# A change to a kernel

A Trainium2 kernel in Tile for eight cores. Each change is traced through the code before it is run; then its result is given, and at the end why.

## The inputs

From the reference program:

~~~python
D_MODEL = 1024
BATCH = 1
SEQ = 512
DEPTH = 2
N_MIXERS = 2
CHUNK = 128
GMLP_WIDTH = 2 * D_MODEL
GMLP_GROUPS = 8
GMLP_GROUP_DIM = GMLP_WIDTH // GMLP_GROUPS
FOX_HEAD_DIM = 64
FOX_HEADS = D_MODEL // FOX_HEAD_DIM
FOX_WIDTH = FOX_HEADS * FOX_HEAD_DIM
Q_BLOCK = 128
D_FF = 4 * D_MODEL
N_GMLP = (DEPTH + 1) // 2
N_FOX = DEPTH // 2
RMS_EPS = 1e-6
LN_EPS = 1e-5
kernel_name = "hybrid_gmlp_fox_sqrelu_trunk"
_drawn_inputs = setup_float32
def setup_float32(seed: int = 0) -> dict:
    key = jax.random.key(0)
    ks = jax.random.split(key, 20)
    f32 = jnp.float32
    D, E, G, W, H, Dh = D_MODEL, GMLP_WIDTH, GMLP_GROUPS, FOX_WIDTH, FOX_HEADS, FOX_HEAD_DIM
    nrm = lambda k, shape, s: jax.random.normal(k, shape, f32) * s
    x = nrm(ks[0], (BATCH, SEQ, D), 1.0)
    gmlp_w_in = nrm(ks[1], (N_GMLP, D, 2 * E), D ** -0.5)
    gmlp_ln_g = 1.0 + nrm(ks[2], (N_GMLP, E), 0.02)
    gmlp_ln_b = nrm(ks[3], (N_GMLP, E), 0.02)
    gmlp_w_s = nrm(ks[4], (N_GMLP, G, CHUNK, CHUNK), CHUNK ** -0.5)
    gmlp_b_s = 1.0 + nrm(ks[5], (N_GMLP, G, CHUNK), 0.1)
    gmlp_w_out = nrm(ks[6], (N_GMLP, E, D), E ** -0.5)
    fox_w_in = nrm(ks[7], (N_FOX, D, 4 * W + H), D ** -0.5)
    fox_b_f = jnp.linspace(0.0, 4.0, H, dtype=f32)[None, :] + nrm(ks[8], (N_FOX, H), 0.1)
    fox_q_g = 1.0 + nrm(ks[9], (N_FOX, Dh), 0.02)
    fox_k_g = 1.0 + nrm(ks[10], (N_FOX, Dh), 0.02)
    fox_w_out = nrm(ks[11], (N_FOX, W, D), W ** -0.5)
    mix_norm_g = 1.0 + nrm(ks[12], (DEPTH, D), 0.02)
    mlp_norm_g = 1.0 + nrm(ks[13], (DEPTH, D), 0.02)
    mlp_w1 = nrm(ks[14], (DEPTH, D, D_FF), D ** -0.5)
    mlp_w2 = nrm(ks[15], (DEPTH, D_FF, D), D_FF ** -0.5)
    return {"x": x, "gmlp_w_in": gmlp_w_in, "gmlp_ln_g": gmlp_ln_g, "gmlp_ln_b": gmlp_ln_b,
            "gmlp_w_s": gmlp_w_s, "gmlp_b_s": gmlp_b_s, "gmlp_w_out": gmlp_w_out,
            "fox_w_in": fox_w_in, "fox_b_f": fox_b_f, "fox_q_g": fox_q_g, "fox_k_g": fox_k_g,
            "fox_w_out": fox_w_out, "mix_norm_g": mix_norm_g, "mlp_norm_g": mlp_norm_g,
            "mlp_w1": mlp_w1, "mlp_w2": mlp_w2}
def setup_float32(seed=0):
    import zlib
    import numpy as np
    out = dict(_drawn_inputs(seed))
    spreads = {}
    factors = {'gmlp_ln_g': 6.803,
     'gmlp_ln_b': 7.147,
     'fox_q_g': 8.0,
     'fox_k_g': 8.0,
     'mix_norm_g': 3.215}
    for name, (base, spread) in spreads.items():
        noise = np.random.default_rng([zlib.crc32(name.encode()), seed]).standard_normal(out[name].shape)
        drawn = base * np.exp(spread * noise) if base else spread * noise
        out[name] = __import__('jax').numpy.asarray(drawn.astype(out[name].dtype))
    for name, factor in factors.items():
        out[name] = (out[name] * factor).astype(out[name].dtype)
    return out
def setup_inputs():
    return {k: jnp.asarray(v).astype(jnp.bfloat16) for k, v in setup_float32(0).items()}
~~~

## The kernel

This version passes the check below.

~~~python
from concourse import bass, mybir
BF = mybir.dt.bfloat16
F32 = mybir.dt.float32
ALU = mybir.AluOpType
ACTF = mybir.ActivationFunctionType
AX = mybir.AxisListType
GROUPS = [list(range(8))]
NCH = 4
I32 = mybir.dt.int32
ALL8 = ("core_a", "core_b", "hbm")
def input_shard_spec():
    return {
        "gmlp_ln_g": (None, ALL8),
        "gmlp_ln_b": (None, ALL8),
        "gmlp_w_s": (None, ALL8, None, None),
        "gmlp_b_s": (None, ALL8, None),
        "gmlp_w_out": (None, ALL8, None),
        "fox_b_f": (None, ALL8),
        "fox_w_out": (None, ALL8, None),
        "mlp_w1": (None, None, ALL8),
        "mlp_w2": (None, ALL8, None),
    }
ORDER = (
    "A.0.0 A.1.0 Aq.0.0 Ax.1.0 Aq.1.0 Ax.0.0 Aq.3.0 B.0.0 A.2.0 A.3.0 Lg.0.0 Ax.3.0 C1.0.0 Ax.2.0 B.1.0 "
    "L1a.0.0 CSP.0.0 Aq.2.0 C1.1.0 B.3.0 L1b.0.0 CST.0.0 C1b.0.0 C1b.1.0 B.2.0 L2a.0.0 C2.0.0 L2b.0.0 "
    "C2.1.0 C3.0.0 C3.1.0 C1.2.0 C1b.2.0 C1.3.0 C4.0.2 C2.2.0 C1b.3.0 C4.1.2 C2.3.0 C3.2.0 C3.3.0 R0.0.0 "
    "C4.2.2 R0.1.1 C4.3.0 R0.2.1 LFa.0.0 TB.0.0 S0.0.1 M1.0.0 LFb.0.0 S0.1.1 M1.1.0 M1.2.0 M2.0.2 LFo.0.0 "
    "R0.3.1 FWa.0.0 S0.2.1 M2.2.2 R1.0.3 FWb.0.2 M2.1.0 S0.3.1 S1.0.2 R1.2.3 M1.3.0 L3a.0.0 F1.0.0 "
    "F1a.0.0 F1b.0.0 Fb.0.0 Fv.0.0 Fq.0.0 S1.2.0 M2.3.2 R1.1.3 F1.2.0 F1a.2.0 Fc1.0.0 Fc2.0.0 F1b.2.0 "
    "Fb.2.0 Fv.2.0 Fc3.0.0 Fc1.2.0 Fq.2.0 R1.3.0 S1.1.1 F2.0.0 Fc2.2.0 F2.2.0 S1.3.2 Fd1.0.0 W3a.0.0 "
    "F1.1.0 Fd2.0.0 F1a.1.0 Fd3.0.0 F1b.1.0 L3b.0.0 Fb.1.0 Fd4.0.0 Fc1.1.0 Fc2.1.0 Fv.1.0 Fc3.2.0 Fc3.1.0 "
    "Fq.1.0 Fd1.1.0 Fd2.1.0 F1.3.0 F1a.3.0 Fd1.2.0 L4a.0.0 Fd3.1.0 F1b.3.0 Fd4.1.0 Fb.3.0 Fd2.2.0 Fv.3.0 "
    "Fd3.2.0 W3b.0.1 Fq.3.0 Fe.0.0 Fc1.3.0 F2.1.0 Fd4.2.0 Fc2.3.0 F31.0.0 Fc3.3.0 Fe.1.0 F30.0.0 F30.1.0 "
    "F31.1.0 Fe.2.0 Fd1.3.0 L4b.0.0 F4.0.0 Fd2.3.0 Fd3.3.0 F4.1.2 Fr1.1.0 Fr0.1.0 Fr1.0.0 Fr0.0.0 Fd4.3.0 "
    "F30.2.0 F5.1.0 F5.0.0 F31.2.0 F6.1.1 Fe.3.0 F2.3.0 F6.0.0 F7.1.1 F4.2.2 Fr0.2.0 Fr1.2.0 F7.0.1 "
    "F30.3.0 F31.3.0 F5.2.0 R2.1.1 F6.2.1 F4.3.2 Fr0.3.0 R2.0.3 Nr.1.0 F7.2.1 Fr1.3.1 S2.1.0 F5.3.0 "
    "N1.1.0 S2.0.2 F6.3.1 R2.2.3 N1.0.0 Nr.0.0 F7.3.3 Nq.1.0 N2.1.2 S2.2.2 Nq.0.0 R2.3.3 N1.2.0 N2.0.3 "
    "Nq.2.0 R3.1.1 S2.3.2 N1.3.0 N2.2.2 Nq.3.0 Nr.3.0 OUT.1.0 N2b.3.0 Nr.2.0 N2a.3.1 R3.0.1 R3.2.0 "
    "R3a.3.0 R3b.3.1 OUT.0.0 OUT.2.0 OUTb.3.0 OUTa.3.0 "
)
def kernel(tc, ins, outs):
    nc = tc.nc
    V, S, G, PE, SY = nc.vector, nc.scalar, nc.gpsimd, nc.tensor, nc.sync
    out = outs[0]
    with (
        tc.sbuf_pool(name="w", bufs=1) as wp,
        tc.sbuf_pool(name="rx", bufs=1) as rp,
        tc.sbuf_pool(name="act", bufs=2) as ap_,
        tc.psum_pool(name="pa", bufs=4) as pa,
        tc.psum_pool(name="pb", bufs=4) as pb,
        tc.manual_schedule(),
    ):
        uid = [0]
        def one(shape, dt, name):
            return wp.tile(shape, dt, name=name)
        def psa(shape, dt=F32):
            uid[0] += 1
            return pa.tile(shape, dt, name=f"pa{uid[0]}", tag="a")
        def psb(shape, dt=F32):
            uid[0] += 1
            return pb.tile(shape, dt, name=f"pb{uid[0]}", tag="b")
        def tmp(shape, dt, tag, bufs=2):
            uid[0] += 1
            return ap_.tile(shape, dt, name=f"{tag}{uid[0]}", tag=tag, bufs=bufs)
        mm = PE.matmul
        SYNC = mybir.DependencyInfo(mybir.DependencyClass.Sync, mybir.DependencyReason.DATA)
        xt = [one([128, 1024], BF, f"xt{c}") for c in range(NCH)]
        rows = one([128, 128], BF, "rows")
        warm = one([128, 2], F32, "warm")
        onesm = one([128, 128], BF, "onesm")
        V.memset(warm[:], 0.0)
        V.memset(onesm[:], 1.0 / 1024)
        gin = one([128, 8, 512], BF, "gin")
        gin_src = ins["gmlp_w_in"][0].rearrange("(k p) f -> p k f", p=128)
        SY.dma_start(out=xt[0][:], in_=ins["x"][0, 0:128, :])
        SY.dma_start(out=rows[0:16, :], in_=ins["mix_norm_g"].rearrange("i (k p) -> (i k) p", p=128))
        S.activation(warm[:, 1:2], warm[:, 0:1], ACTF.Gelu_apprx_tanh)
        SY.dma_start(out=xt[1][:], in_=ins["x"][0, 128:256, :])
        sp_pid = SY.partition_id()
        ac_pid = S.partition_id()
        for q, eng, pid in ((1, S, ac_pid), (0, SY, sp_pid)):
            ks = slice(4 * q, 4 * q + 4)
            for j in range(2):
                eng.dma_start(out=gin[:, ks, 256 * j : 256 * j + 256], in_=gin_src[:, ks, bass.ds(pid * 256 + 2048 * j, 256)])
        for c in range(2, NCH):
            SY.dma_start(out=xt[c][:], in_=ins["x"][0, 128 * c : 128 * c + 128, :])
        ws_raw = one([128, 128], BF, "ws_raw")
        SY.dma_start(out=ws_raw[:], in_=ins["gmlp_w_s"][0, 0])
        lng = one([128, 256], BF, "lng")
        lnb = one([128, 256], BF, "lnb")
        SY.dma_start(out=lng[:], in_=ins["gmlp_ln_g"][0].partition_broadcast(128))
        SY.dma_start(out=lnb[:], in_=ins["gmlp_ln_b"][0].partition_broadcast(128))
        SY.dma_start(out=rows[34:35, :], in_=ins["gmlp_b_s"][0])
        SY.dma_start(out=rows[16:32, :], in_=ins["mlp_norm_g"].rearrange("i (k p) -> (i k) p", p=128))
        for h in range(2):
            SY.dma_start(out=rows[32:33, 64 * h : 64 * h + 64], in_=ins["fox_q_g"][0:1, :])
            SY.dma_start(out=rows[33:34, 64 * h : 64 * h + 64], in_=ins["fox_k_g"][0:1, :])
        gout = one([128, 2, 1024], BF, "gout")
        gout_src = ins["gmlp_w_out"][0].rearrange("(k p) f -> p k f", p=128)
        w1 = [one([128, 8, 512], BF, f"w1_{i}") for i in range(2)]
        w2 = [one([128, 4, 1024], BF, f"w2_{i}") for i in range(2)]
        fw = one([128, 8, 514], BF, "fw")
        fout = one([128, 1024], BF, "fout")
        bf_bc = one([128, 2], BF, "bf_bc")
        bf_half = one([128, 2], F32, "bf_half")
        fsrc = ins["fox_w_in"][0].rearrange("(k p) f -> p k f", p=128)
        last = {}
        def act(*args, **kw):
            last["act"] = S.activation(*args, **kw)
            return last["act"]
        def ld(o, i):
            d = SY.dma_start(out=o, in_=i)
            if "act" in last:
                tc.add_manual_dep(d.ins, last["act"].ins.name, SYNC, reason="pace the weight loads")
        def load_gout(c):
            for q in range(2):
                ld(gout[:, q], gout_src[:, q])
        def load_w1(i, h):
            sa = ins["mlp_w1"][i].rearrange("(k p) f -> p k f", p=128)
            for q in (2 * h, 2 * h + 1):
                ld(w1[i][:, 2 * q : 2 * q + 2, :], sa[:, 2 * q : 2 * q + 2, :])
        def load_w2(i, h):
            sb = ins["mlp_w2"][i].rearrange("(k p) f -> p k f", p=128)
            for q in (2 * h, 2 * h + 1):
                ld(w2[i][:, q], sb[:, q])
        def load_fw(h):
            if h == 0:
                ld(fw[:, :, 256:258], fsrc[:, :, bass.ds(sp_pid * 2 + 4096, 2)])
            for k in (4 * h, 4 * h + 2):
                for j in range(4):
                    ld(fw[:, k : k + 2, 128 * j + j // 2 * 2 : 128 * j + j // 2 * 2 + 128], fsrc[:, k : k + 2, bass.ds(sp_pid * 128 + 1024 * j, 128)])
        def load_fo(c):
            ld(bf_bc[:], ins["fox_b_f"][0].partition_broadcast(128))
            ld(fout[:], ins["fox_w_out"][0])
        loads = dict(
            Lg=load_gout,
            L1a=lambda c: load_w1(0, 0),
            L1b=lambda c: load_w1(0, 1),
            L2a=lambda c: load_w2(0, 0),
            L2b=lambda c: load_w2(0, 1),
            LFa=lambda c: load_fw(0),
            LFb=lambda c: load_fw(1),
            LFo=load_fo,
            L3a=lambda c: load_w1(1, 0),
            L3b=lambda c: load_w1(1, 1),
            L4a=lambda c: load_w2(1, 0),
            L4b=lambda c: load_w2(1, 1),
        )
        ident = one([128, 128], BF, "ident")
        identf = one([128, 128], F32, "identf")
        trif = one([128, 128], F32, "trif")
        cmask = one([128, 128], BF, "cmask")
        mhalf = one([128, 8], F32, "mhalf")
        wsm = one([128, 128], BF, "wsm")
        qT = [one([128, 128], BF, f"qT{c}") for c in range(NCH)]
        G.memset(ident[:], 0.0)
        G.affine_select(out=ident[:], in_=ident[:], pattern=[[-1, 128]], compare_op=ALU.not_equal, fill=1.0, base=0, channel_multiplier=1)
        V.memset(trif[:], 2.0)
        V.memset(cmask[:], 0.0)
        V.memset(mhalf[:], -0.5)
        V.tensor_copy(identf[:], ident[:])
        G.affine_select(out=trif[:], in_=trif[:], pattern=[[1, 128]], compare_op=ALU.is_ge, fill=0.0, base=0, channel_multiplier=-1)
        G.affine_select(out=cmask[:], in_=cmask[:], pattern=[[-1, 128]], compare_op=ALU.is_ge, fill=-1e30, base=0, channel_multiplier=1)
        dv_pid = V.partition_id()
        def keep_warm(n):
            spin = psa([128, 128])
            for _ in range(n):
                PE.matmul(spin[:], onesm[:], onesm[:], start=True, stop=True)
        keep_warm(24)
        cols = one([128, 40], F32, "cols")
        gmix0 = cols[:, 0:8]
        gmix1 = cols[:, 8:16]
        gmlp0 = cols[:, 16:24]
        gmlp1 = cols[:, 24:32]
        qg, kg, bs = cols[:, 32:33], cols[:, 33:34], cols[:, 34:35]
        def bc(ap2, shape):
            return ap2.unsqueeze(2).to_broadcast(shape)
        def bcm(ap2, shape):
            return ap2.unsqueeze(1).to_broadcast(shape)
        rs = {}
        ag = {}
        for s in range(4):
            for c in range(NCH):
                if (s, c) != (3, NCH - 1):
                    rs[s, c] = rp.tile([128, 8, 128], BF, name=f"rs{s}_{c}")
                    ag[s, c] = rp.tile([128, 1024], BF, name=f"ag{s}_{c}")
        rsh = [rp.tile([128, 8, 64], BF, name=f"rsh{q}") for q in range(2)]
        agh = [rp.tile([128, 8, 64], BF, name=f"agh{q}") for q in range(2)]
        st = [rp.tile([128, 8, 6], F32, name=f"st{c}") for c in range(NCH)]
        mr = {(s, c): rp.tile([128, 128], F32, name=f"mr{s}_{c}") for s in (1, 2) for c in range(NCH)}
        souts = [t[:] for t in (*rs.values(), *ag.values(), *st, *mr.values(), *rsh, *agh)]
        nsem = 34 + 3 * NCH
        xo = [one([128, 8, 16], F32, f"xo{c}") for c in range(NCH)]
        z = [one([128, 512], BF, f"z{c}") for c in range(NCH)]
        vt = [one([128, 128], BF, f"vt{c}") for c in range(NCH)]
        kT = one([128, 512], BF, "kT")
        cbn = one([128, 2, 512], F32, "cbn")
        wsT = one([128, 128], BF, "wsT")
        with tc.collective(replica_groups=GROUPS, shared_outs=souts, sems=nsem) as cc:
            sems = iter(cc.sems)
            def bcast(dst, src, pat, kind):
                sem = next(sems)
                inc = cc.remote_dma_broadcast_einops(dst, src, remote_sem=sem, **{kind: pat})
                cc.wait_inc(sem, inc, acquire=[dst])
            live = {}
            def cp(eng, o, i, scale=None):
                if eng == "a":
                    act(o, i, ACTF.Copy, **({} if scale is None else {"scale": scale}))
                elif scale is None:
                    V.tensor_copy(o, i)
                else:
                    V.tensor_scalar(o, i, scale, None, ALU.mult)
            PAIR = ("av", "va", "aa", "vv")
            def A(c, v):
                if c == 0:
                    ct = psa([128, 16], BF)
                    PE.transpose(ct[:], rows[0:16, :], ident[0:16, 0:16])
                    V.tensor_copy(cols[:, 0:16], ct[:])
                xps = psa([128, 4, 128], BF), psb([128, 4, 128], BF)
                for k in range(8):
                    PE.transpose(xps[k // 4][:, k % 4, :], xt[c][:, 128 * k : 128 * k + 128], ident[:])
                hT = tmp([128, 8, 128], BF, "hT", 3)
                V.tensor_tensor(hT[:, 0:4], xps[0][:], bc(gmix0[:, 0:4], [128, 4, 128]), ALU.mult)
                act(hT[:, 4:8], xps[1][:], ACTF.Copy)
                live["hT", c] = hT, xps
                if c == 0:
                    keep_warm(12)
                    for k in range(4, 8):
                        V.tensor_scalar(gin[:, k], gin[:, k], gmix0[:, k : k + 1], None, ALU.mult)
            def Aq(c, v):
                sq = tmp([128, 8, 128], BF, "snd2", 2)
                rstd = tmp([128, 1], F32, "rstdx", 4)
                act(sq[:].rearrange("p a b -> p (a b)"), xt[c][:], ACTF.Square, scale=1.0 / 32, accum_out=rstd[:])
                V.tensor_scalar(rstd[:], rstd[:], 1e-6, None, ALU.add)
                G.tensor_tensor(rstd[:], rstd[:], mhalf[:, 0:1], ALU.pow)
                live["rstd", c] = rstd
            def Ax(c, v):
                for q in range(2):
                    V.tensor_copy(xo[c][:, 4 * q : 4 * q + 4], live["hT", c][1][q][:, :, bass.ds(dv_pid * 16, 16)])
            def B(c, v):
                hT, rstd = live["hT", c][0], live["rstd", c]
                uv = psa([128, 512])
                for k in (4, 5, 6, 7, 0, 1, 2, 3):
                    mm(uv[:], hT[:, k, :], gin[:, k, :], start=(k == 4), stop=(k == 3))
                act(z[c][:], uv[:], ACTF.Gelu_apprx_tanh, scale=rstd[:])
                bst = tmp([128, 6], F32, "bst", 4)
                V.bn_stats(bst[:], z[c][:, 256:512])
                bcast(st[c][:], bst[:], "R p f -> S p R f", "repeat")
            def CSP(c, v):
                G.affine_select(out=wsm[:], in_=ws_raw[:], pattern=[[-1, 128]], compare_op=ALU.is_ge, fill=0.0, base=0, channel_multiplier=1)
            def CST(c, v):
                ct3 = psa([128, 36], BF)
                PE.transpose(ct3[:, 0:35], rows[0:35, :], ident[0:35, 0:35])
                V.tensor_copy(cols[:, 16:35], ct3[:, 16:35])
                V.tensor_scalar(qg, qg, 0.125, None, ALU.mult)
                wps = psa([128, 128], BF)
                PE.transpose(wps[:], wsm[:], ident[:])
                V.tensor_copy(wsT[:], wps[:])
            def evac_a2a(s, c, pA, pB, v):
                snd = tmp([128, 8, 8, 16], BF, "snd", 3)
                sv = snd[:].rearrange("p s d t -> p d s t")
                cp(PAIR[v][0], sv[:, 0:4], pA[:].rearrange("p d (s t) -> p d s t", s=8))
                cp(PAIR[v][1], sv[:, 4:8], pB[:].rearrange("p d (s t) -> p d s t", s=8))
                bcast(rs[s, c][:], snd[:].rearrange("p s d t -> p s (d t)"), "R p S f -> S p R f", "rearrange")
            def reduce_rs(s, c, v):
                if v:
                    t1 = tmp([128, 4, 128], BF, "t1", 1)
                    V.tensor_tensor(t1[:], rs[s, c][:, 0:4], rs[s, c][:, 4:8], ALU.add)
                    t2 = tmp([128, 2, 128], BF, "t2", 1)
                    V.tensor_tensor(t2[:], t1[:, 0:2], t1[:, 2:4], ALU.add)
                    y = tmp([128, 8, 16], F32, "yv")
                    V.tensor_tensor(y[:].rearrange("p d t -> p (d t)"), t2[:, 0], t2[:, 1], ALU.add)
                    return y[:]
                yp = psa([128, 128])
                for r in range(8):
                    mm(yp[:], ident[:], rs[s, c][:, r, :], start=(r == 0), stop=(r == 7))
                return yp[:].rearrange("p (d t) -> p d t", d=8)
            def send_x(s, c, a, b, op=ALU.add):
                h = tmp([128, 16, 8], BF, "h", 4)
                V.tensor_tensor(h[:].rearrange("p t d -> p d t"), a, b, op)
                bcast(ag[s, c][:].rearrange("p (r f) -> p r f", r=8), h[:].rearrange("p t d -> p (t d)"), "R p f -> S p R f", "repeat")
                return h
            def send_ms(s, c, h, v):
                m = tmp([128, 16], F32, "msend", 4)
                if v == 2:
                    ss = psa([128, 16, 8])
                    mm(ss[:], onesm[:], h[:], start=True, stop=True)
                    V.tensor_reduce(m[:], ss[:], AX.X, ALU.add)
                else:
                    ss = psa([128, 16])
                    for k in range(8):
                        mm(ss[:], onesm[:], h[:, :, k], start=(k == 0), stop=(k == 7))
                    cp("av"[v], m[:], ss[:])
                bcast(mr[s, c][:].rearrange("p (r t) -> p r t", r=8), m[:], "R p f -> S p R f", "repeat")
            def mean_sq(dst, s, c):
                mm(dst, mr[s, c][0:1, :], identf[0:1, 0:1], start=True, stop=True)
            def rhs(s, c, k):
                return ag[s, c][:].rearrange("p (n d) -> p d n", d=8)[:, k]
            def C1(c, v):
                mv = tmp([128, 2], F32, "mv", 4)
                V.bn_aggr(mv[:], st[c][:].rearrange("p r f -> p (r f)"))
                rv = tmp([128, 1], F32, "rv", 4)
                V.tensor_scalar(rv[:], mv[:, 1:2], 1e-5, None, ALU.add)
                G.tensor_tensor(rv[:], rv[:], mhalf[:, 0:1], ALU.pow)
                live["mv", c] = mv, rv
            def C1b(c, v):
                v1 = tmp([128, 256], F32, "v1", 2)
                V.scalar_tensor_tensor(v1[:], z[c][:, 256:512], live["mv", c][0][:, 0:1], lng[:], ALU.subtract, ALU.mult)
                live["v1", c] = v1
            def C2(c, v):
                v1, rv = live["v1", c], live["mv", c][1]
                vn = tmp([128, 256], BF, "vn", 3)
                V.scalar_tensor_tensor(vn[:], v1[:], rv[:], lnb[:], ALU.mult, ALU.add)
                sp = psa([128, 256])
                mm(sp[:], wsT[:], vn[:], start=True, stop=True)
                live["sp", c] = sp
            def C3(c, v):
                o = tmp([128, 256], BF, "o")
                V.scalar_tensor_tensor(o[:], live["sp", c][:], bs, z[c][:, 0:256], ALU.add, ALU.mult)
                ops = psa([128, 2, 128], BF)
                for j in range(2):
                    PE.transpose(ops[:, j, :], o[:, 128 * j : 128 * j + 128], ident[:])
                oT = tmp([128, 2, 128], BF, "oT", 3)
                cp("av"[v], oT[:], ops[:])
                live["oT", c] = oT
            def C4(c, v):
                oT = live["oT", c]
                pp = [psb([128, 4, 128]) for _ in range(2)]
                for d in range(8):
                    for k in range(2):
                        mm(pp[d // 4][:, d % 4, :], gout[:, k, 128 * d : 128 * d + 128], oT[:, k, :], start=(k == 0), stop=(k == 1))
                evac_a2a(0, c, *pp, v)
            def R0(c, v):
                y = reduce_rs(0, c, v)
                V.tensor_tensor(xo[c][:], xo[c][:], y, ALU.add)
                send_x(0, c, xo[c][:], bc(gmlp0, [128, 8, 16]), ALU.mult)
                sq = tmp([128, 8, 16], BF, "sqo", 4)
                act(sq[:], xo[c][:], ACTF.Square)
                live["sq", c] = sq
            def S0(c, v):
                r2 = tmp([128, 16], F32, "r2", 4)
                if v:
                    ss = psa([128, 8, 16])
                    mm(ss[:], onesm[:], live["sq", c][:], start=True, stop=True)
                    V.tensor_reduce(r2[:], ss[:].rearrange("p d t -> p t d"), AX.X, ALU.add)
                    V.tensor_scalar(r2[:], r2[:], 1e-6, None, ALU.add)
                else:
                    ss = psa([128, 16])
                    for k in range(8):
                        mm(ss[:], onesm[:], live["sq", c][:, k, :], start=(k == 0), stop=(k == 7))
                    V.tensor_scalar(r2[:], ss[:], 1e-6, None, ALU.add)
                V.reciprocal(r2[:], r2[:])
                live["r2", c] = r2
            def fold(w, g, q, v):
                for j, eng in enumerate(("vvva", "vvaa", "aaaa", "vvvv")[v]):
                    k = 4 * q + j
                    cp(eng, w[:, k], w[:, k], g[:, k : k + 1])
            def FWb(c, v):
                fold(fw, gmix1, 1, v)
                V.tensor_scalar(bf_half[:], bf_bc[:], 0.5, None, ALU.mult)
            def m1(s, i, c):
                hp = psa([128, 4, 128])
                for f in range(4):
                    for k in range(8):
                        mm(hp[:, f, :], w1[i][:, k, 128 * f : 128 * f + 128], rhs(s, c, k), start=(k == 0), stop=(k == 7))
                r = tmp([128, 8, 64], BF, "relu", 2)
                act(r[:].rearrange("p a b -> p (a b)"), hp[:].rearrange("p a b -> p (a b)"), ACTF.Relu)
                a = tmp([128, 4, 128], BF, "sqr", 3)
                rv = r[:].rearrange("p a b -> p (a b)")
                V.tensor_tensor(a[:].rearrange("p a b -> p (a b)"), rv, rv, ALU.mult)
                live["a", s, c] = a
            def M1(c, v):
                m1(0, 0, c)
            def N1(c, v):
                m1(2, 1, c)
            def M2(c, v):
                a = live["a", 0, c]
                pp = [psb([128, 4, 128]) for _ in range(2)]
                for d in range(8):
                    for k in range(4):
                        mm(pp[d // 4][:, d % 4, :], w2[0][:, k, 128 * d : 128 * d + 128], a[:, k, :], start=(k == 0), stop=(k == 3))
                evac_a2a(1, c, *pp, v)
            def R1(c, v):
                y = reduce_rs(1, c, v // 2)
                y2 = tmp([128, 8, 16], F32, "y2", 3)
                V.tensor_tensor(y2[:], y, bcm(live["r2", c][:], [128, 8, 16]), ALU.mult)
                h = send_x(1, c, y2[:], xo[c][:])
                square(c, h, v % 2)
                V.tensor_tensor(xo[c][:], xo[c][:], y2[:], ALU.add)
            def square(c, h, v):
                sq = tmp([128, 16, 8], BF, "sqh", 4)
                if v:
                    V.tensor_tensor(sq[:], h[:], h[:], ALU.mult)
                else:
                    act(sq[:], h[:], ACTF.Square)
                live["sqh", c] = sq
            def S1(c, v):
                send_ms(1, c, live["sqh", c], v)
            def S2(c, v):
                send_ms(2, c, live["sqh", c], v)
            def F1(c, v):
                pq = psa([128, 258])
                for k in range(8):
                    mm(pq[:], rhs(1, c, k), fw[:, k, 0:258], start=(k == 0), stop=(k == 7))
                mc = psa([128, 1])
                mean_sq(mc[:], 1, c)
                pv = psa([128, 256])
                for k in range(8):
                    mm(pv[:], rhs(1, c, k), fw[:, k, 258:514], start=(k == 0), stop=(k == 7))
                live["pj", c] = pq, pv, mc
            def F1a(c, v):
                mc = live["pj", c][2]
                rh = tmp([128, 1], F32, "rh", 4)
                V.tensor_scalar(rh[:], mc[:], 4.0, 4e-6, ALU.mult, ALU.add)
                eq = tmp([128, 1], F32, "eq", 4)
                V.tensor_scalar(eq[:], mc[:], 1e-6, 1e-12, ALU.mult, ALU.add)
                G.tensor_tensor(rh[:], rh[:], mhalf[:, 0:1], ALU.pow)
                live["rh", c] = rh, eq
            def F1b(c, v):
                pq = live["pj", c][0]
                rq = tmp([128, 4], F32, "rq", 4)
                for j in range(4):
                    sq = tmp([128, 64], F32, "sqq", 2)
                    act(sq[:], pq[:, 64 * j : 64 * j + 64], ACTF.Square, scale=0.125, accum_out=rq[:, j : j + 1])
                V.tensor_scalar(rq[:], rq[:], live["rh", c][1][:], None, ALU.add)
                G.tensor_tensor(rq[:], rq[:], mhalf[:, 0:4], ALU.pow)
                live["rq", c] = rq
            def Fb(c, v):
                u = tmp([128, 2], F32, "u", 4)
                V.scalar_tensor_tensor(u[:], live["pj", c][0][:, 256:258], live["rh", c][0][:], bf_half[:], ALU.mult, ALU.add)
                e = tmp([128, 2], F32, "e", 4)
                V.scalar_tensor_tensor(e[:], u[:], -1.0, u[:], ALU.mult, ALU.min)
                act(e[:], e[:], ACTF.Exp, scale=2.0)
                live["u", c] = u, e
            def Fq(c, v):
                qn = tmp([128, 4, 64], F32, "qn", 2)
                V.tensor_tensor(qn[:], live["pj", c][0][:, 0:256].rearrange("p (j f) -> p j f", j=4), bc(live["rq", c][:], [128, 4, 64]), ALU.mult)
                live["qn", c] = qn
            def Fv(c, v):
                pv, rh = live["pj", c][1], live["rh", c][0][:]
                cp("av"[v], vt[c][:], pv[:, 0:128], rh)
                sg = tmp([128, 128], F32, "sg", 4)
                act(sg[:], pv[:, 128:256], ACTF.Tanh, scale=rh)
                live["sg", c] = sg
            def Fc1(c, v):
                e = live["u", c][1]
                nu = tmp([128, 2], F32, "nu", 4)
                V.scalar_tensor_tensor(nu[:], e[:], 6.0, e[:], ALU.add, ALU.mult)
                de = tmp([128, 2], F32, "de", 4)
                V.tensor_scalar(de[:], e[:], 8.0, 12.0, ALU.mult, ALU.add)
                live["nu", c] = nu, de
            def Fc2(c, v):
                de = live["nu", c][1]
                V.reciprocal(de[:], de[:])
            def Fc3(c, v):
                nu, de = live["nu", c]
                V.tensor_tensor(nu[:], nu[:], de[:], ALU.mult)
                E = tmp([128, 2], F32, "E", 4)
                act(E[:], nu[:], ACTF.Exp, scale=2.0)
                live["E", c] = E
            def Fd1(c, v):
                e, E = live["u", c][1], live["E", c]
                num = tmp([128, 2], F32, "num", 4)
                V.scalar_tensor_tensor(num[:], e[:], 1.0, E[:], ALU.add, ALU.subtract)
                den = tmp([128, 2], F32, "den", 4)
                V.scalar_tensor_tensor(den[:], e[:], 1.0, E[:], ALU.add, ALU.add)
                live["num", c] = num, den
            def Fd2(c, v):
                den = live["num", c][1]
                V.reciprocal(den[:], den[:])
                y0, u = live["nu", c][0], live["u", c][0]
                V.scalar_tensor_tensor(y0[:], u[:], 0.0, y0[:], ALU.min, ALU.subtract)
            def Fd3(c, v):
                num, den = live["num", c]
                V.tensor_tensor(num[:], num[:], den[:], ALU.mult)
            def Fd4(c, v):
                nl = tmp([128, 2], F32, "nl", 4)
                V.tensor_tensor(nl[:], live["num", c][0][:], live["nu", c][0][:], ALU.subtract)
                live["nl", c] = nl
            def F2(c, v):
                qn = live["qn", c]
                qkT = [psa([128, 128]) for _ in range(2)]
                for j in range(2):
                    PE.transpose(qkT[j][:], qn[:, 2 * j : 2 * j + 2, :].rearrange("p a b -> p (a b)"), identf[:])
                cp("va"[v], qT[c][:], qkT[0][:], qg)
                cp("av"[v], kT[:, 128 * c : 128 * c + 128], qkT[1][:], kg)
            def Fe(c, v):
                nl = live["nl", c]
                cb = psa([128, 2, 128])
                for h in range(2):
                    mm(cb[:, h, :], nl[:, h : h + 1].to_broadcast([128, 128]), trif[:], start=True, stop=True)
                dst = cbn[:, :, 128 * c : 128 * c + 128]
                if c == 0:
                    V.tensor_copy(dst, cb[:])
                else:
                    V.tensor_tensor(dst, cb[:], cbn[:, :, 128 * c - 1 : 128 * c].to_broadcast([128, 2, 128]), ALU.add)
            def F3(h, c):
                n = 128 * (c + 1)
                sc = psa([128, 512])
                hs = slice(64 * h, 64 * h + 64)
                mm(sc[:, 0:n], qT[c][hs, :], kT[hs, 0:n], start=True, stop=False)
                mm(sc[:, n - 128 : n], ident[:], cmask[:], start=False, stop=True)
                L = tmp([128, 512], F32, "L", 2)
                nm = tmp([128, 1], F32, "nm", 4)
                V.tensor_tensor_reduce(L[:, 0:n], sc[:, 0:n], cbn[:, h, 0:n], -1.0, 3e38, ALU.add, ALU.min, nm[:])
                P = tmp([128, 512], BF, "P", 4)
                rsum = tmp([128, 1], F32, "rsum", 8)
                act(P[:, 0:n], L[:, 0:n], ACTF.Exp, scale=-1.0, bias=nm[:], accum_out=rsum[:])
                live["P", h, c] = P, rsum
            def Fr(h, c, v):
                rsum = live["P", h, c][1]
                V.reciprocal(rsum[:], rsum[:])
                hs = slice(64 * h, 64 * h + 64)
                if ("sgr", c) not in live:
                    live["sgr", c] = tmp([128, 128], F32, "sgr", 4)
                if v:
                    V.tensor_scalar(live["sgr", c][:, hs], live["sg", c][:, hs], rsum[:], rsum[:], ALU.mult, ALU.add)
                else:
                    act(live["sgr", c][:, hs], live["sg", c][:, hs], ACTF.Identity, scale=rsum[:], bias=rsum[:])
            def F4(c, v):
                pts = []
                for h in range(2):
                    pt = psa([128, 4, 128], BF)
                    P = live["P", h, c][0]
                    for j in range(c + 1):
                        PE.transpose(pt[:, j, :], P[:, 128 * j : 128 * j + 128], ident[:])
                    PT = tmp([128, 4, 128], BF, "PT", 4)
                    cp(PAIR[v][h], PT[:, 0 : c + 1, :], pt[:, 0 : c + 1, :])
                    pts.append(PT)
                live["PT", c] = pts
            def F5(c, v):
                ot = psa([128, 128])
                og = tmp([128, 128], BF, "og", 3)
                for h in range(2):
                    hs = slice(64 * h, 64 * h + 64)
                    for j in range(c + 1):
                        mm(ot[:, hs], live["PT", c][h][:, j, :], vt[j][:, hs], start=(j == 0), stop=(j == c))
                V.tensor_tensor(og[:], ot[:], live["sgr", c][:], ALU.mult)
                live["og", c] = og
            def F6(c, v):
                ogp = psa([128, 128], BF)
                PE.transpose(ogp[:], live["og", c][:], ident[:])
                ogT = tmp([128, 128], BF, "ogT", 3)
                cp("av"[v], ogT[:], ogp[:])
                live["ogT", c] = ogT
            def F7(c, v):
                pp = [psb([128, 4, 128]) for _ in range(2)]
                for d in range(8):
                    mm(pp[d // 4][:, d % 4, :], fout[:, 128 * d : 128 * d + 128], live["ogT", c][:], start=True, stop=True)
                evac_a2a(2, c, *pp, v)
            def R2(c, v):
                y = reduce_rs(2, c, v // 2)
                square(c, send_x(2, c, y, xo[c][:]), v % 2)
            def Nq(c, v):
                mc = psa([128, 1])
                mean_sq(mc[:], 2, c)
                r2 = tmp([128, 1], F32, "r2n", 4)
                V.tensor_scalar(r2[:], mc[:], 1e-6, None, ALU.add)
                V.reciprocal(r2[:], r2[:])
                live["r2n", c] = r2
            def Nr(c, v):
                src = ag[2, c][:].rearrange("p (n d) -> p d n", d=8)
                if c < NCH - 1:
                    res = tmp([128, 128], BF, "res", 3)
                    V.tensor_copy(res[:].unsqueeze(1), src[:, bass.ds(dv_pid, 1)])
                    live["res", c] = res
                else:
                    sel = tmp([128, 64], BF, "sel", 1)
                    V.tensor_copy(sel[:], ident[:, bass.ds((dv_pid % 2) * 64, 64)])
                    live["sel"] = sel
                    for q in range(2):
                        res = tmp([128, 128], BF, f"resh{q}", 1)
                        V.tensor_copy(res[:].unsqueeze(1), src[:, bass.ds(dv_pid // 2 + 4 * q, 1)])
                        live["resh", q] = res
            def N2(c, v):
                a, r2 = live["a", 2, c], live["r2n", c]
                snd = tmp([128, 8, 128], BF, "snd2", 2)
                pp = [psb([128, 4, 128]) for _ in range(2)]
                for q in range(2):
                    for k in range(4):
                        mm(pp[q][:], a[:, k, :], w2[1][:, k, 512 * q : 512 * q + 512], start=(k == 0), stop=(k == 3))
                for q in range(2):
                    cp(PAIR[v][q], snd[:, 4 * q : 4 * q + 4], pp[q][:], r2[:])
                bcast(rs[3, c][:], snd[:], "R p S f -> S p R f", "rearrange")
            def R3(c, v):
                yp = psa([128, 128])
                mm(yp[:], live["res", c][:], ident[:], start=True, stop=False)
                for r in range(8):
                    mm(yp[:], ident[:], rs[3, c][:, r, :], start=False, stop=(r == 7))
                h = tmp([128, 128], BF, "hlast", 2)
                cp("av"[v], h[:], yp[:])
                bcast(ag[3, c][:].rearrange("p (r f) -> p r f", r=8), h[:], "R p f -> S p R f", "repeat")
            def N2h(q, c, v):
                a, r2 = live["a", 2, c], live["r2n", c]
                snd = tmp([128, 8, 64], BF, "relu", 2)
                pp = [psb([128, 4, 64]) for _ in range(2)]
                for b in range(2):
                    for k in range(4):
                        d0 = 512 * q + 256 * b
                        mm(pp[b][:], a[:, k, :], w2[1][:, k, d0 : d0 + 256], start=(k == 0), stop=(k == 3))
                for b in range(2):
                    cp(PAIR[v][b], snd[:, 4 * b : 4 * b + 4], pp[b][:], r2[:])
                bcast(rsh[q][:], snd[:], "R p S f -> S p R f", "rearrange")
            def R3h(q, c, v):
                yp = psa([128, 64])
                mm(yp[:], live["resh", q][:], live["sel"][:], start=True, stop=False)
                for r in range(8):
                    mm(yp[:], ident[:], rsh[q][:, r, :], start=False, stop=(r == 7))
                h = tmp([128, 64], BF, "hlasth", 2)
                cp("av"[v], h[:], yp[:])
                bcast(agh[q][:], h[:], "R p f -> S p R f", "repeat")
            def OUT(c, v):
                SY.dma_start(out=out[0, 128 * c : 128 * c + 128, :], in_=ag[3, c][:])
            def OUTh(q, c):
                SY.dma_start(out=out[0, 128 * c : 128 * c + 128, 512 * q : 512 * q + 512], in_=agh[q][:].rearrange("p r f -> p (r f)"))
            stages = dict(A=A, Aq=Aq, B=B, C1=C1, C2=C2, C3=C3, C4=C4, R0=R0, S0=S0, M1=M1, M2=M2, R1=R1)
            stages.update(F1=F1, F1a=F1a, F1b=F1b, S1=S1, S2=S2, Fb=Fb, Fq=Fq, Fv=Fv, Fc1=Fc1, Fc2=Fc2, Fc3=Fc3, Fd1=Fd1, Fd2=Fd2, Fd3=Fd3, Fd4=Fd4, CSP=CSP, Ax=Ax, C1b=C1b, Nr=Nr, CST=CST, F2=F2, Fe=Fe,  F4=F4, F5=F5, F6=F6, F7=F7)
            stages.update(R2=R2, Nq=Nq, N1=N1, N2=N2, R3=R3, OUT=OUT, FWb=FWb)
            stages["F30"] = lambda c, v: F3(0, c)
            stages["F31"] = lambda c, v: F3(1, c)
            stages["Fr0"] = lambda c, v: Fr(0, c, v)
            stages["Fr1"] = lambda c, v: Fr(1, c, v)
            stages["N2a"] = lambda c, v: N2h(0, c, v)
            stages["N2b"] = lambda c, v: N2h(1, c, v)
            stages["R3a"] = lambda c, v: R3h(0, c, v)
            stages["R3b"] = lambda c, v: R3h(1, c, v)
            stages["OUTa"] = lambda c, v: OUTh(0, c)
            stages["OUTb"] = lambda c, v: OUTh(1, c)
            stages["FWa"] = lambda c, v: fold(fw, gmix1, 0, v)
            stages["W3a"] = lambda c, v: fold(w1[1], gmlp1, 0, v)
            stages["W3b"] = lambda c, v: fold(w1[1], gmlp1, 1, v)
            stages["TB"] = lambda c, v: act(warm[:, 1:2], warm[:, 0:1], ACTF.Exp)
            stages.update({k: (lambda f: lambda c, v: f(c))(f) for k, f in loads.items()})
            items = ORDER.split()
            last_b = max(i for i, t in enumerate(items) if t[:2] == "B.")
            for i, item in enumerate(items):
                name, c, v = item.split(".")
                stages[name](int(c), int(v))
                if i == last_b:
                    keep_warm(12)
~~~

## The check

Each version is built for the chip and then run in the instruction-level simulator with its race detector on. The run must end, and the outputs must be finite and agree with the reference within bounds. A version can fail by a data race, a semaphore race, a deadlock, NaN or inf, wrong values, a read of memory that it has not written, or a refusal by the build. The simulator fills memory that was never written with NaN and refuses most reads of bytes that still belong to an earlier tile. Tile gives a tile its slot at its first write; tiles of one tag take their slots in the order in which the code first writes them, while other ready work may be reordered; a deadlock over slots is found when the kernel is built. The race detector takes semaphore waits and drains, with what follows from them, as order. Queue order serves between TensorE's matmuls and transposes, except in the row-tile case below; on another engine it does not order a compute instruction's write after an earlier compute instruction's read, whatever the distance. It also counts as data races, when nothing orders them, two engines on one PSUM bank and 32-partition quadrant, reads included; two matmuls from different row tiles of one tiling mode into one bank and quadrant; and two Pool instructions in which different Q7 cores both read or both write the same 16 partitions, the cores being counted from each operand's start partition. A wait on an engine's compute instruction covers its earlier compute instructions. Most reads of SBUF or PSUM bytes last written under another tensor's name are refused, padding included.

## Change 1, to the kernel above

~~~diff
--- before.py
+++ after.py
@@ -21,22 +21,22 @@
         "mlp_w2": (None, ALL8, None),
     }
 ORDER = (
-    "A.0.0 A.1.0 Aq.0.0 Ax.1.0 Aq.1.0 Ax.0.0 Aq.3.0 B.0.0 A.2.0 A.3.0 Lg.0.0 Ax.3.0 C1.0.0 Ax.2.0 B.1.0 "
-    "L1a.0.0 CSP.0.0 Aq.2.0 C1.1.0 B.3.0 L1b.0.0 CST.0.0 C1b.0.0 C1b.1.0 B.2.0 L2a.0.0 C2.0.0 L2b.0.0 "
-    "C2.1.0 C3.0.0 C3.1.0 C1.2.0 C1b.2.0 C1.3.0 C4.0.2 C2.2.0 C1b.3.0 C4.1.2 C2.3.0 C3.2.0 C3.3.0 R0.0.0 "
-    "C4.2.2 R0.1.1 C4.3.0 R0.2.1 LFa.0.0 TB.0.0 S0.0.1 M1.0.0 LFb.0.0 S0.1.1 M1.1.0 M1.2.0 M2.0.2 LFo.0.0 "
-    "R0.3.1 FWa.0.0 S0.2.1 M2.2.2 R1.0.3 FWb.0.2 M2.1.0 S0.3.1 S1.0.2 R1.2.3 M1.3.0 L3a.0.0 F1.0.0 "
-    "F1a.0.0 F1b.0.0 Fb.0.0 Fv.0.0 Fq.0.0 S1.2.0 M2.3.2 R1.1.3 F1.2.0 F1a.2.0 Fc1.0.0 Fc2.0.0 F1b.2.0 "
-    "Fb.2.0 Fv.2.0 Fc3.0.0 Fc1.2.0 Fq.2.0 R1.3.0 S1.1.1 F2.0.0 Fc2.2.0 F2.2.0 S1.3.2 Fd1.0.0 W3a.0.0 "
-    "F1.1.0 Fd2.0.0 F1a.1.0 Fd3.0.0 F1b.1.0 L3b.0.0 Fb.1.0 Fd4.0.0 Fc1.1.0 Fc2.1.0 Fv.1.0 Fc3.2.0 Fc3.1.0 "
-    "Fq.1.0 Fd1.1.0 Fd2.1.0 F1.3.0 F1a.3.0 Fd1.2.0 L4a.0.0 Fd3.1.0 F1b.3.0 Fd4.1.0 Fb.3.0 Fd2.2.0 Fv.3.0 "
-    "Fd3.2.0 W3b.0.1 Fq.3.0 Fe.0.0 Fc1.3.0 F2.1.0 Fd4.2.0 Fc2.3.0 F31.0.0 Fc3.3.0 Fe.1.0 F30.0.0 F30.1.0 "
-    "F31.1.0 Fe.2.0 Fd1.3.0 L4b.0.0 F4.0.0 Fd2.3.0 Fd3.3.0 F4.1.2 Fr1.1.0 Fr0.1.0 Fr1.0.0 Fr0.0.0 Fd4.3.0 "
-    "F30.2.0 F5.1.0 F5.0.0 F31.2.0 F6.1.1 Fe.3.0 F2.3.0 F6.0.0 F7.1.1 F4.2.2 Fr0.2.0 Fr1.2.0 F7.0.1 "
-    "F30.3.0 F31.3.0 F5.2.0 R2.1.1 F6.2.1 F4.3.2 Fr0.3.0 R2.0.3 Nr.1.0 F7.2.1 Fr1.3.1 S2.1.0 F5.3.0 "
-    "N1.1.0 S2.0.2 F6.3.1 R2.2.3 N1.0.0 Nr.0.0 F7.3.3 Nq.1.0 N2.1.2 S2.2.2 Nq.0.0 R2.3.3 N1.2.0 N2.0.3 "
-    "Nq.2.0 R3.1.1 S2.3.2 N1.3.0 N2.2.2 Nq.3.0 Nr.3.0 OUT.1.0 N2b.3.0 Nr.2.0 N2a.3.1 R3.0.1 R3.2.0 "
-    "R3a.3.0 R3b.3.1 OUT.0.0 OUT.2.0 OUTb.3.0 OUTa.3.0 "
+    "A.0.0 Ax.0.0 Aq.0.0 Aq.1.0 A.1.0 Ax.1.0 Aq.2.0 Aq.3.0 B.0.0 Lg.0.0 A.3.0 A.2.0 C1.0.0 Ax.3.0 B.1.0 "
+    "C1b.0.0 C1.1.0 L1a.0.0 CSP.0.0 B.2.0 C1b.1.0 L1b.0.0 Ax.2.0 C1.2.0 L2a.0.0 C1b.2.0 B.3.0 CST.0.0 "
+    "C2.0.0 L2b.0.0 TB.0.0 C2.2.0 C3.0.0 C3.2.1 C1.3.0 C4.0.2 C2.1.0 C4.2.2 C1b.3.0 C2.3.0 C3.1.0 C3.3.0 "
+    "R0.0.0 C4.1.2 R0.2.1 C4.3.0 LFa.0.0 S0.0.0 R0.1.1 M1.0.0 LFb.0.0 R0.3.1 M1.2.0 M2.0.1 S0.1.1 LFo.0.0 "
+    "S0.2.1 FWa.0.1 S0.3.1 M1.1.0 M2.2.1 R1.0.2 M2.1.2 S1.0.2 FWb.0.0 L3a.0.0 R1.2.3 M1.3.0 F1.0.0 "
+    "F1a.0.0 L3b.0.0 F1b.0.0 Fb.0.0 Fq.0.0 Fv.0.0 S1.2.2 M2.3.2 F1.2.0 R1.1.3 F1a.2.0 F1b.2.0 W3a.0.1 "
+    "Fb.2.0 Fc1.0.0 Fq.2.0 Fv.2.0 R1.3.0 S1.1.1 F2.2.0 W3b.0.0 Fc2.0.0 F2.0.1 Fc3.0.0 Fc1.2.0 S1.3.2 "
+    "F1.1.0 F1a.1.0 Fd1.0.0 Fc2.2.0 F1b.1.0 Fb.1.0 Fd2.0.0 Fd3.0.0 Fc3.2.0 Fv.1.0 Fc1.1.0 Fc2.1.0 Fc3.1.0 "
+    "Fq.1.0 Fd1.2.0 F1.3.0 Fd1.1.0 Fd4.0.0 F1a.3.0 Fd2.1.0 Fd2.2.0 F1b.3.0 Fb.3.0 Fd3.2.0 Fv.3.1 Fc1.3.0 "
+    "Fc2.3.0 Fd3.1.0 Fc3.3.0 Fq.3.0 Fd4.1.0 Fe.0.0 Fd1.3.0 F30.0.0 Fd4.2.0 L4a.0.0 F31.0.0 Fd2.3.0 Fe.1.0 "
+    "F2.1.0 Fr1.0.0 Fd3.3.0 Fe.2.0 F4.0.2 Fr0.0.0 L4b.0.0 F30.1.0 F31.1.0 F5.0.0 F31.2.0 Fd4.3.0 F6.0.1 "
+    "F4.1.1 Fr0.1.0 Fr1.1.0 F30.2.0 Fe.3.0 F2.3.1 F5.1.0 F7.0.1 F4.2.2 Fr0.2.0 Fr1.2.0 F6.1.1 F30.3.0 "
+    "F7.1.1 F31.3.0 F5.2.0 R2.0.1 Fr1.3.0 F6.2.1 F4.3.1 S2.0.0 R2.1.2 Fr0.3.1 F7.2.2 F5.3.0 N1.0.0 F6.3.0 "
+    "R2.2.2 S2.1.2 N1.1.0 F7.3.1 Nq.0.0 Nr.1.0 N2.0.3 S2.2.2 R2.3.3 N1.2.0 Nr.0.0 Nq.1.0 Nr.2.0 N2.1.0 "
+    "R3.0.1 N1.3.0 Nq.2.0 OUT.0.0 S2.3.2 Nr.3.0 R3.1.1 N2.2.1 Nq.3.0 OUT.1.0 N2b.3.1 N2a.3.0 R3.2.1 "
+    "R3b.3.0 R3a.3.0 OUT.2.0 OUTb.3.0 OUTa.3.0 "
 )
 def kernel(tc, ins, outs):
     nc = tc.nc
~~~

### Trace

1. The diff has one hunk: the `ORDER` string. No stage body, shape, pool, `bufs` count or semaphore count changes.
   - Rows 1-3: A/Aq/Ax/B/C1/C1b/C2/C3/C4. Tags `hT`, `snd2`, `v1`, `vn`, `o`, `oT`, `mv`, `rv`; both PSUM tags; `TB` moves up.
   - Rows 4-7: R0, S0, M1, M2, folds, R1, S1, F1. Tags `sqr`, `snd`, `r2`, `sqh`, and weights `fw`, `w1[1]`.
   - Rows 8-12: the attention stages. Tags `qn`, `P`, `PT`, `sgr`, `og`, `ogT`; buffers `cbn`, `kT`.
   - Rows 13-15: R2, N1, Nq, N2, R3, OUT. Tags `res`, `r2n`, `snd2`, `relu`.
   - Variant digits choose the copy engine or reduction form.

2. Does every stage still follow its producers? In the front, `A.c` precedes `B.c`, and `Aq.c` precedes `B.c`. `CSP` precedes `CST`, and `CST` precedes `C2.0`, which reads `wsT`, and `C3.0`, which reads `bs`. `B.3` precedes `C1.3`, and `L1a`/`L1b` precede `M1.0`. In the middle, `S0.c` precedes `R1.c` for 0, 2, 1, 3. `LFa` precedes `FWa`, `LFb` and `LFo` precede `FWb`, and `FWb` precedes `F1.0`. `L3a` precedes `W3a`, and `L3b` precedes `W3b`. Each `S1.c` precedes `F1.c`. No missing `live` entry appears here.

3. Attention order. `Fe` runs 0, 1, 2, 3, each after its `Fd4`, so the `cbn[:, :, 128 * c - 1 : 128 * c]` carry is present. `F30.1` follows `F2.1`; `F31.2` follows `F2.1`, `F2.2` and `Fe.2`; `F30.3` follows `F2.3` and `Fe.3`. Both `Fr0.c` and `Fr1.c` precede `F5.c`; for c=3, `Fr1.3` and `Fr0.3` both come before it. `Fd2.2` follows `Fd1.2` and precedes `Fd3.2`. The tail has `Nq.c` before `N2.c`, and `Nr.c` before `R3.c`. The data order holds.

4. Tag `hT`, 3 slots: writers are A0, A1, A3, A2. The fourth, A2, reuses A0's slot. Its readers are `B.0`, printed before A2; `Ax` reads `xps`, not `hT`. This closes.

5. PSUM tag `a`, 4 slots, in the front. x2's tile lives from `A.2` to `Ax.2`, across `B.1` and `B.2`. Each `uv` is drained by the Gelu inside its own stage, and x3 goes at `Ax.3`, so at most three tiles are live. In the middle, `F1` holds `pq`, `mc` and `pv`. `Fq.0`/`Fv.0` precede `F1.2`, `Fq.2`/`Fv.2` precede `F2.2`, and `Fq.1` precedes `F1.3`. At the C2/C3 mix, sp0 and sp2 plus one `ops` make three. This closes too.

6. Tag `v1`: `v1 = tmp([128, 256], F32, "v1", 2)`, two slots. The write is in `C1b`, a Vector `scalar_tensor_tensor`; the only read is in `C2`: `V.scalar_tensor_tensor(vn[:], v1[:], rv[:], lnb[:], ...)`. The new sequence of those stages is C1b.0, C1b.1, C1b.2, C2.0, C2.2, C2.1, C1b.3, C2.3. First trip: v1(0) takes slot 0. Second: v1(1) takes slot 1. Third: C1b.2 needs a slot while v1(0) is still to be read in C2.0 and v1(1) in C2.1, and both reads come later in the string.

7. Could a slot be freed another way? The read of v1(0) and the write of v1(2) are both Vector instructions, and the write is issued first. The Trainium skill's PSUM page describes the Vector queue as strict FIFO, so the read cannot pass a blocked write on the engine. The one escape is the builder hoisting C2.0's Vector work ahead of C1b.2. The body is under `tc.manual_schedule()`, with `ORDER` the written schedule, so the printed lines point to the order being kept. Under the old string the sequence was C1b.0, C1b.1, C2.0, C2.1, C1b.2, C2.2, C1b.3, C2.3: never more than two tiles live. The excess is therefore new.

8. Does an explicit edge also fix the order? `ld` ties loads to the last activation; `L2a` and `L2b` sit on either side of C1b.2 but gate only `w2`. Nothing in the semaphores forces or lifts the `v1` wait. It is a slot cycle: C1b.2 waits for the release of v1(0), that release waits for C2.0's read, and the read is queued behind C1b.2.

9. Other tags, briefly. `oT` (3): C3.0, C3.2, then C4.0, C4.2, before C3.1 and C3.3; closed. `sqr` (3): M1.0, M1.2, M2.0, M1.1, M2.2, M2.1, M1.3; at most two live. `qn` (2): Fq.0, Fq.2, F2.2, F2.0, Fq.1, Fq.3, F2.1, F2.3; closed. `P` (4): the fifth, at `F31.2`, follows `F4.0`; the sixth, at `F30.2`, follows `F4.1`; the seventh, at `F30.3`, needs only chunk 1's tile, also read by `F4.1`. `PT` (4): `F4.2` follows F5.0 and F5.1, and `F4.3` follows F5.2. `res` (3): three uses in all. `mv`/`rv` (4): one per chunk.

10. Semaphores: `bcast` takes `next(sems)` in issue order, identically on all cores. The number of broadcasts is unchanged because the stage set is the same, so `nsem` still fits.

11. Ranking: data order, PSUM lifetimes and semaphores hold, and the other short-lived tags traced fit their slot counts. The `v1` tag asks for three live tiles in two slots with the releasing reads behind the blocked write on the same queue. That is met when the kernel is built, independent of data or timing. The remaining doubt is whether the builder moves the ready C2.0 work ahead. The forecast is a slot deadlock.

Verdict before the run: it deadlocks (chance of passing: 17 in 100).

### Result

The version deadlocked.

~~~text
concourse.bass_interp.DeadlockException: Deadlock detected!
Tile v138_440 (needed by I-441, InstTensorScalarPtr from kernel.py::308) is waiting for a slot of tag 'v1' of pool 'act' (bufs=2); all of that tag's slots are held by v130_403, v135_427.
If the tiles on a line above must be live at the same time, raise bufs= for their tag or give some of them another tag.
Core 0, ins I-453, InstBNStats from kernel.py::247 deadlocked waiting for instruction I-441, InstTensorScalarPtr from kernel.py::308 to start in instruction I-453
Core 0, ins I-454, InstRemoteDMABroadcastHostgenTriggerAnt from kernel.py::203 deadlocked waiting for instruction I-453, InstBNStats from kernel.py::247 to complete in instruction I-454
Core 0, ins I-455, InstRemoteWaitInc from kernel.py::204 deadlocked waiting for instruction I-454, InstRemoteDMABroadcastHostgenTriggerAnt from kernel.py::203 to complete in instruction I-455
Core 0, ins I-471, InstTensorCopy from kernel.py::254 deadlocked waiting for instruction I-453, InstBNStats from kernel.py::247 to start in instruction I-471
Core 0, ins I-472, InstTensorScalarPtr from kernel.py::255 deadlocked waiting for instruction I-471, InstTensorCopy from kernel.py::254 to complete in instruction I-472
Core 0, ins I-475, InstTensorCopy from kernel.py::258 deadlocked waiting for instruction I-472, InstTensorScalarPtr from kernel.py::255 to start in instruction I-475
Core 0, ins I-477, InstTensorScalarPtr from kernel.py::313 deadlocked waiting for instruction I-475, InstTensorCopy from kernel.py::258 to start in instruction I-477
Core 0, ins I-479, InstMatmult from kernel.py::315 deadlocked waiting for instruction I-475, InstTensorCopy from kernel.py::258 to complete in instruction I-479
Core 0, ins I-479, InstMatmult from kernel.py::315 deadlocked waiting for instruction I-477, InstTensorScalarPtr from kernel.py::313 to complete in instruction I-479
Core 0, ins I-484, InstTensorScalarPtr from concourse/ke
~~~

## Trying a fix

Step 6 found this fault: v138_440 is C1b.2's v1, written by I-441, while v130_403 and v135_427, C1b.0's and C1b.1's, await C2.0 and C2.1. I-453, B.3's bn_stats, only queues behind. Moving C1b.2 behind C2.0 supplies a free slot and keeps the tag's two buffers.

~~~diff
--- before.py
+++ after.py
@@ -23,6 +23,6 @@
 ORDER = (
     "A.0.0 Ax.0.0 Aq.0.0 Aq.1.0 A.1.0 Ax.1.0 Aq.2.0 Aq.3.0 B.0.0 Lg.0.0 A.3.0 A.2.0 C1.0.0 Ax.3.0 B.1.0 "
-    "C1b.0.0 C1.1.0 L1a.0.0 CSP.0.0 B.2.0 C1b.1.0 L1b.0.0 Ax.2.0 C1.2.0 L2a.0.0 C1b.2.0 B.3.0 CST.0.0 "
-    "C2.0.0 L2b.0.0 TB.0.0 C2.2.0 C3.0.0 C3.2.1 C1.3.0 C4.0.2 C2.1.0 C4.2.2 C1b.3.0 C2.3.0 C3.1.0 C3.3.0 "
+    "C1b.0.0 C1.1.0 L1a.0.0 CSP.0.0 B.2.0 C1b.1.0 L1b.0.0 Ax.2.0 C1.2.0 L2a.0.0 B.3.0 CST.0.0 "
+    "C2.0.0 L2b.0.0 TB.0.0 C1b.2.0 C2.2.0 C3.0.0 C3.2.1 C1.3.0 C4.0.2 C2.1.0 C4.2.2 C1b.3.0 C2.3.0 C3.1.0 C3.3.0 "
     "R0.0.0 C4.1.2 R0.2.1 C4.3.0 LFa.0.0 S0.0.0 R0.1.1 M1.0.0 LFb.0.0 R0.3.1 M1.2.0 M2.0.1 S0.1.1 LFo.0.0 "
     "S0.2.1 FWa.0.1 S0.3.1 M1.1.0 M2.2.1 R1.0.2 M2.1.2 S1.0.2 FWb.0.0 L3a.0.0 R1.2.3 M1.3.0 F1.0.0 "
~~~

C2.0 now reads the first v1 before C1b.2 writes the third, and C2.2 and C2.1 both precede C1b.3, so two slots suffice. No buffer grows, and z, mv and rv of chunk 2 stay live. The other tags, PSUM lifetimes and attention stages recount within their slots. A fault hidden behind the first, in the later rows, is the remaining risk, and it looks small. Chance of passing: 90 in 100.

The patched version passed the check.

The run confirms that two `v1` slots suffice once `C1b.2` stands behind `C2.0`, and that the check finds no fault in the later rows of this order; the patched version was not run on a chip. The patch cures the fault. It gives up one placement of the change, the early `C1b.2`, and keeps the rest. Another place to mend is the count in `tmp([128, 256], F32, "v1", 2)`, at 1 KiB more per partition for one more slot.

## Why change 1 failed

A tile waits for a free slot of its tag, and a slot comes free only when its tile's last use, here a read, has run. The rule comes from the check's own description and from the message, which also shows later Vector work held behind the blocked write. The earlier `ORDER` ran `C1b.0`, `C1b.1`, `C2.0`, `C2.1`, `C1b.2`, so no more than two `v1` tiles were live.

On a chip. The build stops while the instructions are being ordered, so no program exists and nothing reaches a chip.

The trace in hindsight. Steps 6, 7 and 8 decided it, and they hold. The orders given for `oT`, `sqr`, `qn`, `P` and `PT` match the new `ORDER`, and 46 broadcasts fit `nsem`. Step 1's listing stops at row 15, while the new `ORDER` has sixteen rows.

Step 7 left open whether the builder would move `C2.0` ahead. The result settles it: the written Vector order was kept. The patched version, with only `C1b.2` moved, settles that the rest of the new order builds and passes the check.

To carry over. When an edit reorders stages under `tc.manual_schedule()`, count for each tag how many tiles are live at once, each from its first write to its last use, and compare that with `bufs`. An excess deadlocks when no use that would free a slot can run before the blocked write; here both releasing reads sat behind that write on the same engine.
